# A change to a kernel

A Trainium2 kernel in Tile. Each change is traced through the code before it is run; then its result is given, and at the end why.

## The inputs

From the reference program:

~~~python
D_MODEL = 1024
BATCH = 1
SEQ = 512
DEPTH = 1
N_HEADS_A = 8
N_KV_HEADS_A = 2
HEAD_DIM_A = 64
IDX_HEADS = 8
IDX_DIM = 64
TOPK_MAX = 256
Q_BLOCK = 128
CONV_CH = 512
CONV_WIDTH = 31
N_MEM = 256
MEM_HEADS = 4
MEM_HEAD_DIM = 128
N_BRANCHES = 3
N_GROUPS = 4
EXPERTS_PER_GROUP = 8
N_EXPERTS = N_GROUPS * EXPERTS_PER_GROUP
TOP_K_INNER = 2
D_FF_EXPERT = 256
ROPE_THETA = 10000.0
EPS = 1e-6
SPLIT_SIZES = (
    N_HEADS_A * HEAD_DIM_A,
    N_KV_HEADS_A * HEAD_DIM_A,
    N_KV_HEADS_A * HEAD_DIM_A,
    IDX_HEADS * IDX_DIM,
    IDX_DIM,
    IDX_HEADS,
    2 * CONV_CH,
    MEM_HEADS * MEM_HEAD_DIM,
    N_BRANCHES * D_MODEL,
)
IN_COLS = sum(SPLIT_SIZES)
kernel_name = "hybrid_dsa_conformer_memory_hiermoe"
_drawn_inputs = setup_inputs
def setup_inputs(seed: int = 0) -> dict:
    key = jax.random.key(seed)
    ks = jax.random.split(key, 28)
    f32 = jnp.float32
    L = DEPTH
    def nrm(k, shape, fan_in):
        return jax.random.normal(k, shape, f32) * (fan_in ** -0.5)
    def gain(k, shape):
        return 1.0 + 0.05 * jax.random.normal(k, shape, f32)
    def small(k, shape, s):
        return s * jax.random.normal(k, shape, f32)
    return {
        "x": jax.random.normal(ks[0], (BATCH, SEQ, D_MODEL), f32),
        "mem": jax.random.normal(ks[1], (BATCH, N_MEM, D_MODEL), f32),
        "g_mix": gain(ks[2], (L, D_MODEL)),
        "w_in": nrm(ks[3], (L, D_MODEL, IN_COLS), D_MODEL),
        "b_gate": small(ks[4], (L, N_BRANCHES * D_MODEL), 0.02),
        "g_qa": gain(ks[5], (L, HEAD_DIM_A)),
        "g_ka": gain(ks[6], (L, HEAD_DIM_A)),
        "g_idx_k": gain(ks[7], (L, IDX_DIM)),
        "conv_w": nrm(ks[8], (L, CONV_WIDTH, 1, CONV_CH), CONV_WIDTH),
        "conv_b": small(ks[9], (L, CONV_CH), 0.02),
        "ln_g": gain(ks[10], (L, CONV_CH)),
        "ln_b": small(ks[11], (L, CONV_CH), 0.02),
        "g_mem": gain(ks[12], (L, D_MODEL)),
        "w_mem_kv": nrm(ks[13], (L, D_MODEL, 2 * MEM_HEADS * MEM_HEAD_DIM), D_MODEL),
        "g_qm": gain(ks[14], (L, MEM_HEAD_DIM)),
        "g_km": gain(ks[15], (L, MEM_HEAD_DIM)),
        "w_br_a": nrm(ks[16], (L, N_HEADS_A * HEAD_DIM_A, D_MODEL), N_HEADS_A * HEAD_DIM_A),
        "w_br_b": nrm(ks[17], (L, CONV_CH, D_MODEL), CONV_CH),
        "w_br_m": nrm(ks[18], (L, MEM_HEADS * MEM_HEAD_DIM, D_MODEL), MEM_HEADS * MEM_HEAD_DIM),
        "w_o": nrm(ks[19], (L, D_MODEL, D_MODEL), D_MODEL),
        "g_ffn": gain(ks[20], (L, D_MODEL)),
        "w_rg": nrm(ks[21], (L, D_MODEL, N_GROUPS), D_MODEL),
        "b_rg": small(ks[22], (L, N_GROUPS), 0.01),
        "w_re": nrm(ks[23], (L, D_MODEL, N_EXPERTS), D_MODEL),
        "b_re": small(ks[24], (L, N_EXPERTS), 0.01),
        "w_up": nrm(ks[25], (L, N_EXPERTS, D_MODEL, 2 * D_FF_EXPERT), D_MODEL),
        "w_down": nrm(ks[26], (L, N_EXPERTS, D_FF_EXPERT, D_MODEL), D_FF_EXPERT),
    }
def setup_inputs(seed=0):
    import zlib
    import numpy as np
    out = dict(_drawn_inputs(seed))
    spreads = {}
    factors = {'b_gate': 6.985,
     'g_qa': 3.334,
     'g_ka': 4.107,
     'ln_b': 11.698,
     'g_mem': 3.831,
     'g_qm': 5.763,
     'g_km': 5.743,
     'b_rg': 10.811,
     'b_re': 14.3,
     'conv_b': 6.149,
     'ln_g': 4.329,
     'g_ffn': 3.533}
    for name, (base, spread) in spreads.items():
        noise = np.random.default_rng([zlib.crc32(name.encode()), seed]).standard_normal(out[name].shape)
        drawn = base * np.exp(spread * noise) if base else spread * noise
        out[name] = __import__('jax').numpy.asarray(drawn.astype(out[name].dtype))
    for name, factor in factors.items():
        out[name] = (out[name] * factor).astype(out[name].dtype)
    return out
~~~

## The kernel

This version passes the check below. Parts that the changes do not touch are left out, as marked.

~~~python
from contextlib import ExitStack
import numpy as np
import concourse.bass as bass
import concourse.tile as tile
from concourse import mybir
F32 = mybir.dt.float32
F32R = mybir.dt.float32r
F16 = mybir.dt.float16
BF16 = mybir.dt.bfloat16
I32 = mybir.dt.int32
U32 = mybir.dt.uint32
AF = mybir.ActivationFunctionType
ALU = mybir.AluOpType
AX = mybir.AxisListType
PSUM = bass.MemoryType.PSUM
DRAM = bass.MemoryType.DRAM
P = 128
D = 1024
S = 512
NT = S // P
KD = D // P
NH = 8
HD = 64
CC = 512
CW = 31
NM = 256
MH = 4
NG = 4
EPG = 8
NE = 32
FF = 256
NW = NE // 2
CAP = 64
EPS = 1e-6
BIG = 1.0e30
GONE = -3.0e38
NPRE = 4
JX = 9
def pair(j):
    e = (j // EPG) * 2 * EPG + j % EPG
    return e, e + EPG
TURN = list(range(NPRE, NW)) + list(range(NPRE))
TURN.insert(TURN.index(JX) + 2, NW)
EARLY = [e for j in TURN[:NPRE] for e in pair(j)]
ENGS = (mybir.EngineType.Pool, mybir.EngineType.Activation, mybir.EngineType.PE,
        mybir.EngineType.DVE, mybir.EngineType.SP)
C_OFF = {}
# ... lines 48 to 52 left out
C_KEEP = C_OFF["ident"][0]
C_COLS = _n
S_OFF = {}
# ... lines 56 to 61 left out
S_COLS = _n
W_KEYS = ([(n, c) for c in range(4) for n in ("cg", "ca", "qm")] + [(n, k) for n in ("kv", "wo") for k in range(KD)]
          + [("pj", b, c) for b in range(3) for c in range(4)] + [("gt", b, c) for b in range(3) for c in range(8)]
          + [("rkv", i) for i in range(3)] + [(n, i) for n in ("rqi", "rqa") for i in range(4)])
RING = 3
RING_A = 9
RING_B = 6
SPLIT = 3
RINGS = (("w3", RING_B), ("w1", RING_A), ("ot", 4), ("mg", 4), ("w", RING), ("wh", SPLIT), ("wl", SPLIT), ("xc", 2),
         ("hw", 3), ("hx", 2), ("wg", 1), ("s5", 2))
CONV_LOW = 1500
TOPK_LOW = 900
def build(nc, tc, I, O, dbg=None):
    V, A, G, T, SY = nc.vector, nc.scalar, nc.gpsimd, nc.tensor, nc.sync
    es = ExitStack()
    with es:
        cpool = es.enter_context(tc.tile_pool(name="cpool", bufs=1))
        wpool = es.enter_context(tc.tile_pool(name="wpool", bufs=RING))
        spool = es.enter_context(tc.tile_pool(name="spool", bufs=SPLIT))
        mpool = es.enter_context(tc.tile_pool(name="mpool", bufs=1))
        dpool = es.enter_context(tc.tile_pool(name="dpool", bufs=1, space=DRAM))
        h2d = dpool.tile([S, D], F32, name="h2d")
        def mark(label):
            if dbg and hasattr(dbg, "mark"):
                dbg.mark(label)
        xt0 = [mpool.tile([P, D], F32, name=f"x{t}", tag="mg", bufs=4) for t in range(NT)]
        p1a, p1b, pps = ExitStack(), ExitStack(), ExitStack()
        hp = es.enter_context(tc.tile_pool(name="hp", bufs=1, side="right"))
        bp = p1b.enter_context(tc.tile_pool(name="bp", bufs=1, side="right"))
        gp = p1a.enter_context(tc.tile_pool(name="gp", bufs=1))
        cst = cpool.tile([P, C_KEEP], F32, name="cst")
        csg = gp.tile([P, C_COLS - C_KEEP], F32, name="csg")
        sm = gp.tile([P, S_COLS], F32, name="sm")
        A.dma_start(sm[:, 0:2 * KD], I["sm"][:, 0:2 * KD])
        C = {k: cst[:, a:b] if b <= C_KEEP else csg[:, a - C_KEEP:b - C_KEEP] for k, (a, b) in C_OFF.items()}
        Q = {k: sm[:, a:b] for k, (a, b) in S_OFF.items()}
        ident = C["ident"]
        identr = cpool.tile([P, P], F32R, name="identr")
        tri16 = cpool.tile([P, 2 * P], BF16, name="tri16")
        nhalf = cpool.tile([P, 16], F32, name="nhalf")
        G.memset(nhalf, -0.5)
        def small(name, n, dt=F32, tag="small", bufs=16):
            return cpool.tile([P, n], dt, name=name, tag=tag, bufs=bufs)
        def split_into(wh, wl, w):
            A.copy(wh, w)
            V.tensor_sub(wl, w, wh.bitcast(F32))
        def raw_w(*key):
            w = wpool.tile([P, 1024], F32, name="w", tag="w")
            SY.dma_start(w, I["wp"][W_KEYS.index(key)])
            return w
        def split_w(w, n=1024):
            wh = spool.tile([P, 1024], F32R, name="wh", tag="wh")
            wl = spool.tile([P, 1024], F32R, name="wl", tag="wl")
            split_into(wh[:, :n], wl[:, :n], w[:, :n])
            return wh, wl
        def next_w(*key, n=1024):
            return split_w(raw_w(*key), n)
        def rsqrt(out, src, mul, add):
            V.tensor_scalar(out, src, mul, add, op0=ALU.mult, op1=ALU.add)
            G.tensor_tensor(out, out, nhalf[:, :out.shape[1]], op=ALU.pow)
        def evac_split(hi, lo, ps, scale=None):
            if scale is None:
                A.copy(hi, ps)
                V.tensor_sub(lo, ps, hi.bitcast(F32))
            else:
                A.activation(hi, ps, AF.Copy, scale=scale)
                V.scalar_tensor_tensor(lo, ps, scale, hi.bitcast(F32), op0=ALU.mult, op1=ALU.subtract)
        def mm3(ps, ah, al, bh, bl, first, last):
            T.matmul(ps, ah, bh, start=first, stop=False)
            T.matmul(ps, ah, bl, start=False, stop=False)
            T.matmul(ps, al, bh, start=False, stop=last)
        pp = pps.enter_context(tc.tile_pool(name="pp", bufs=1, space=PSUM))
        def mmt(name="mm"):
            return pp.tile([P, 512], F32, name=name, tag="mm", bufs=3)
        def pvt(name="pv"):
            return pp.tile([P, 512], F32, name=name, tag="pv", bufs=1)
        def sct(name="sc"):
            return pp.tile([P, 512], F32, name=name, tag="sc", bufs=2)
        def trt(dt=F32):
            return pp.tile([P, 512], dt, name="tr", tag="tr", bufs=2)
        BUFS = dict(A=8, B=8, gt=8, y=4, pt=5, ph=2, pl=2, ms=4)
        def g2(tag, name, dt=F32, shape=(P, 512)):
            pool = bp if tag in ("A", "B") else gp
            return pool.tile(list(shape), dt, name=name, tag=tag, bufs=BUFS[tag])
        def h_pairs(name):
            hi, lo = [], []
            for k in range(KD):
                if k >= 3:
                    x2 = hp.tile([P, 1024], F32R, name=f"{name}{k}", tag="hw" if k < 6 else "hx", bufs=3 if k < 6 else 2)
                    hi.append(x2[:, 0:512])
                    lo.append(x2[:, 512:1024])
                    continue
                tags = ("xh", "xl") if k < 2 else ("th", "ah")
                hi.append(hp.tile([P, 512], F32R, name=f"{name}h{k}", tag=tags[0], bufs=2 if k < 2 else 1))
                lo.append(hp.tile([P, 512], F32R, name=f"{name}l{k}", tag=tags[1], bufs=2 if k < 2 else 1))
            return hi, lo
        def ot_pair(name):
            return [[hp.tile([P, 2, S], F32R, name=f"{name}{v}{i}", tag="ot", bufs=4) for i in range(2)] for v in "hl"]
        conv_w = gp.tile([P, 4 * CW], F32, name="conv_wh")
        bgate = gp.tile([P, 24], F32, name="bgate")
        lng = gp.tile([P, 8], F32, name="lng")
        gqk = gp.tile([P, 1], F32, name="gqk")
        b_r = cpool.tile([P, 36], F32, name="b_r")
        gwr = cpool.tile([P, KD * 36], F32, name="gwr")
        def rope_tables(g, name):
            t = gp.tile([P, NT, 4, 32], F32, name=name)
            cos = C["cos"].rearrange("p (t d) -> p t d", t=NT)
            sin = C["sin"].rearrange("p (t d) -> p t d", t=NT)
            g1 = g[:, None, 0:32].to_broadcast([P, NT, 32])
            g2_ = g[:, None, 32:64].to_broadcast([P, NT, 32])
            V.tensor_mul(t[:, :, 0, :], cos, g1)
            V.tensor_mul(t[:, :, 1, :], sin, g2_)
            V.tensor_mul(t[:, :, 2, :], cos, g2_)
            V.tensor_mul(t[:, :, 3, :], sin, g1)
            return t
        def sum_sq(ss, xt, on_act, tag="ms"):
            junk = g2(tag, "junk", BF16, (P, D))
            if on_act:
                A.activation(junk, xt, AF.Square, accum_out=ss)
            else:
                V.tensor_tensor_reduce(junk, xt, xt, scale=1.0, scalar=0.0, op0=ALU.mult, op1=ALU.add, accum_out=ss)
        mark("mem kv")
        kv_raw = [raw_w("kv", 0)]
        mx = [hp.tile([P, D], F32, name=f"m{i}", tag=("hx", "hw")[i // 2], bufs=2 + i // 2) for i in range(4)]
        SY.dma_start(mx[0], I["memt"][0])
        kv_raw.append(raw_w("kv", 1))
        SY.dma_start(mx[1], I["memt"][1])
        SY.dma_start(csg[:, 0:P], I["cst"][:, C_KEEP:C_KEEP + P])
        kv_raw.append(raw_w("kv", 2))
        mh = [g2("A", f"mh{k}", F32R) for k in range(4)]
        ml = [g2("A", f"ml{k}", F32R) for k in range(4)]
# ... lines 193 to 197 left out
        def transpose_x():
            for k in range(KD):
                ps = (trt if k % 2 == 0 else sct)()
                for t in range(NT):
                    T.transpose(ps[:, t * P:(t + 1) * P], xn[2 * t + k // 4][:, (k % 4) * P:(k % 4 + 1) * P], ident)
                evac_split(hh[k], hl[k], ps, Q["g_mix"][:, k:k + 1])
# ... lines 204 to 257 left out
        ident = identr.bitcast(F32)
        def cm_unit(ps, wh, wl, rh=None, rl=None, parts=1):
            rh, rl = rh or hh, rl or hl
            n = len(rh)
            for i in range(parts):
                for a, b in ((wh, rh), (wl, rh), (wh, rl)):
                    for k in range(i * n // parts, (i + 1) * n // parts):
                        T.matmul(ps, a[:, k * P:(k + 1) * P], b[k], start=(a is wh and b is rh and k == 0),
                                 stop=(b is rl and k == n - 1))
        mark("conv")
        U = [gp.tile([P, CW - 1 + S], F32, name=f"u{c}", tag="u", bufs=4) for c in range(4)]
        Y = [None] * 4
        def conv_tap(c, j):
            w = conv_w[:, c * CW + j:c * CW + j + 1]
            if j == 0:
                Y[c] = g2("y", f"y{c}")
                V.tensor_scalar(Y[c], U[c][:, 0:S], w, Q["conv_b"][:, c:c + 1], op0=ALU.mult, op1=ALU.add)
            else:
                V.scalar_tensor_tensor(Y[c], U[c][:, j:j + S], w, Y[c], op0=ALU.mult, op1=ALU.add)
# ... lines 277 to 303 left out
        QM, PM = {}, {}
# ... lines 305 to 344 left out
        def mem_s2(h):
            pts = PM.pop(h)
            pv = pvt("pvm")
            for b in range(2):
                ps = trt()
                for t in range(NT):
                    o = (t % 2) * 256 + b * P
                    T.transpose(ps[:, t * P:(t + 1) * P], pts[t // 2][:, o:o + P], ident)
                ph, pl = g2("ph", "pmh", F32R), g2("pl", "pml", F32R)
                evac_split(ph, pl, ps)
                mm3(pv, vmh[b][:, h * P:(h + 1) * P], vml[b][:, h * P:(h + 1) * P], ph, pl, b == 0, b == 1)
            evac_split(omh[h // 2][:, h % 2, :], oml[h // 2][:, h % 2, :], pv)
        def gate_unit(b, c):
            ps = mmt("gate")
            cm_unit(ps, *next_w("gt", b, c))
            t = g2("gt", "gt")
            A.activation(t, ps, AF.Tanh, scale=0.5, bias=bgate[:, b * 8 + c:b * 8 + c + 1])
            return t
        MG = [None] * 4
        def merged(c):
            if MG[c // 2] is None:
                MG[c // 2] = mpool.tile([P, 1024], F32, name=f"mg{c // 2}", tag="mg", bufs=4)
            return MG[c // 2][:, (c % 2) * 512:(c % 2 + 1) * 512]
        def proj_units(b, gates, oh, ol, post=None):
            for c2 in range(4):
                for i in range(2):
                    c = 2 * c2 + i
                    if len(gates) <= c:
                        gates.append(gate_unit(b, c))
                wh, wl = next_w("pj", b, c2)
                for i in range(2):
                    c = 2 * c2 + i
                    ps = mmt("proj")
                    cm_unit(ps, wh[:, i * 512:(i + 1) * 512], wl[:, i * 512:(i + 1) * 512],
                            [oh[k // 2][:, k % 2, :] for k in range(4)], [ol[k // 2][:, k % 2, :] for k in range(4)], 2)
                    g = gates[c]
                    if MG[c // 2] is None or b == 2:
                        V.scalar_tensor_tensor(merged(c), g, 1.0, ps, op0=ALU.add, op1=ALU.mult)
                    else:
                        V.scalar_tensor_tensor(g, g, 1.0, ps, op0=ALU.add, op1=ALU.mult)
                        V.tensor_add(merged(c), merged(c), g)
# ... lines 386 to 389 left out
        for h in range(MH + 1):
            if h < MH:
                mem_s1(h)
            if h + 1 < MH:
                qm_unit(h + 1)
            elif len(gm) < 4:
                gm.append(gate_unit(2, len(gm)))
            if h >= 1:
                mem_s2(h - 1)
            if len(gm) < 4 and h > 0:
                gm.append(gate_unit(2, len(gm)))
        mark("A proj")
        def tm_group(cols, per, tiles, raws):
            ps = [mmt(f"tm{t}") if i < 3 else pvt(f"tm{t}") for i, t in enumerate(tiles)]
            k = 0
            while k < KD:
                nk = min(per, KD - k)
                wh, wl = next_w(raws, k // per, n=nk * cols)
                for j in range(nk):
                    for i, t in enumerate(tiles):
                        mm3(ps[i][:, 0:cols], hh[k][:, t * P:(t + 1) * P], hl[k][:, t * P:(t + 1) * P],
                            wh[:, j * cols:(j + 1) * cols], wl[:, j * cols:(j + 1) * cols], k == 0, k == KD - 1)
                    k += 1
            out = []
            for i, t in enumerate(tiles):
                r = g2("pt", raws)
                A.copy(r[:, 0:cols], ps[i][:, 0:cols])
                out.append(r)
            return out
        tq = rope_tables(Q["g_qa"], "tq")
# ... lines 420 to 439 left out
        wix = gp.tile([P, 32], F32, name="wix")
# ... lines 441 to 493 left out
        QI = {}
# ... lines 495 to 500 left out
        def idx_scores(t):
            n = (t + 1) * P
            sc = gp.tile([P, CW - 1 + S], F32, name=f"score{t}", tag="u", bufs=4)[:, 0:n]
# ... lines 504 to 519 left out
        def topk(t):
            with tc.high_priority(offset=-TOPK_LOW):
                for r in range(16):
                    v8 = small(f"v8{t}", 8, tag="v8", bufs=4)
                    V.max(v8, sel[t])
                    V.match_replace(sel[t], v8, sel[t], GONE)
                V.tensor_scalar(sel[t], sel[t], GONE * 0.5, -BIG, op0=ALU.is_gt, op1=ALU.mult)
# ... lines 527 to 532 left out
        rsa = gp.tile([P, 32], F32, name="rsa")
        raws = tm_group(512, 2, range(NT), "rqa")
        QA = {}
# ... lines 536 to 577 left out
        PA = {}
# ... lines 579 to 626 left out
        for n in range(len(steps) + 1):
            if n < len(steps):
                a_s1(*steps[n])
            if 0 < n < len(steps):
                ga.append(gate_unit(0, len(ga)))
            if n >= 1:
                a_s2(*steps[n - 1])
        ga.append(gate_unit(0, len(ga)))
        mark("proj A")
        proj_units(0, ga, oah, oal)
# ... lines 637 to 645 left out
        ea = es.enter_context(tc.tile_pool(name="ea", bufs=1, reuse_waits="tile"))
        rp = es.enter_context(tc.tile_pool(name="rp", bufs=1, side="right", reuse_waits="tile"))
        at_pos = {}
        def expert_at(e):
            return nc.values_load(ordi[0:1, e:e + 1], engines=(mybir.EngineType.SP,), min_val=0, max_val=NE - 1,
                                  skip_runtime_bounds_check_because="an index of 32 values")
        def chunk(e, c):
            if e in EARLY:
                return I["we"][e, c]
            if e not in at_pos:
                at_pos[e] = expert_at(e)
            return I["we"][bass.ds(at_pos[e], 1), c].rearrange("o p n -> (o p) n")
        seq = []
        for j, last in zip(TURN + [None], [None] + TURN):
            if j is not None and j != NW:
                seq += [(e, c) for c in range(3) for e in pair(j)]
            if last is not None and last != NW:
                seq += [(e, 4 + f) for f in range(2) for e in pair(last)]
            if j is not None and j != NW:
                seq += [(e, 3) for e in pair(j)]
        pools = dict(ot=hp, hw=hp, hx=hp, w3=rp, xc=rp, w1=ea, w=wpool, wh=spool, wl=spool, s5=ea, wg=ea, mg=mpool)
        slots = [tag for tag, n in RINGS for _ in range(n)]
        bufs = {tag: slots.count(tag) for tag in slots}
        fetched, used = [], [0]
        def fetch(count, behind=None):
            for n in range(len(fetched), min(len(fetched) + count, len(seq))):
                tag = slots[n % len(slots)]
                w = pools[tag].tile([P, 1024], F32, name="we", tag=tag, bufs=bufs[tag])
                if behind is not None and tag == "s5":
                    G.tensor_copy(w[:, 0:1], behind[:, 0:1])
                e, c = seq[n]
                SY.dma_start(w, chunk(e, c))
                fetched.append(w)
        def expert_raw(e, c):
            n = used[0]
            assert seq[n] == (e, c)
            used[0] += 1
            if len(fetched) <= n:
                fetch(n + 1 - len(fetched))
            w, fetched[n] = fetched[n], None
            return w
        def eat(tag, name, bufs=1, dt=F32):
            return ea.tile([P, 1024], dt, name=name, tag=tag, bufs=bufs)
        x_v = I["xt"].rearrange("k p n -> p k n")
        X = []
        for c in range(KD // 2):
            xt = rp.tile([P, 2, S], F32, name=f"xr{c}", tag="xc", bufs=2)
            SY.dma_start(xt, x_v[:, 2 * c:2 * c + 2])
            X.append(xt)
        wo_raw = [raw_w("wo", c) for c in range(KD)]
        gB = eat("wg", "gB")
        A.dma_start(gB, I["gf"].to_broadcast([P, D]))
        out_v = O["out"][0:S, :].rearrange("(t p) d -> p t d", p=P)
        h2d_v = h2d.rearrange("(t p) d -> p t d", p=P)
        fetch(RING_B + RING_A + 4 + 4)
        lg = sct("lg")
        zz = eat("s4a", "zz")
        G.memset(zz[:, 0:148], 0.0)
        T.matmul(lg[:, 0:148], zz[:, 0:P], zz[:, 0:148], start=True, stop=False)
        lists = pvt("lists")
        def back(c, xs):
            ps = trt()
            for t in range(NT):
                T.transpose(ps[:, t * P:(t + 1) * P], xs[:, t * P:(t + 1) * P], ident)
            ys = eat("s5", "x1t", 2)
            if c < KD - 2:
                A.activation(xs[:, 512:1024], ps, AF.Square)
                V.reduce_sum(sqs[:, :, c], xs[:, 512:1024].rearrange("p (t d) -> p t d", t=NT), axis=AX.X)
            A.copy(ys[:, 0:512], ps)
            g = gB[:, None, c * P:(c + 1) * P].to_broadcast([P, NT, P])
            V.tensor_mul(ys[:, 512:1024].rearrange("p (t d) -> p t d", t=NT), ps.rearrange("p (t d) -> p t d", t=NT), g)
            y3 = ys.rearrange("p (s t d) -> p s t d", s=2, t=NT)
            (SY if c >= KD - 2 else A).dma_start(h2d_v[:, :, c * P:(c + 1) * P], y3[:, 1])
            A.dma_start(out_v[:, :, c * P:(c + 1) * P], y3[:, 0])
        sqs = ea.tile([P, NT, KD], F32, name="sqs")
        XS = [None] * KD
        def logits(c):
            xs = XS[c]
            for t in range(NT):
                T.matmul(lg[:, t * 36:(t + 1) * 36], xs[:, t * P:(t + 1) * P], gwr[:, c * 36:(c + 1) * 36],
                         start=False, stop=False)
                if c >= KD - 2:
                    T.matmul(lg[:, 144 + t:145 + t], xs[:, 512 + t * P:512 + (t + 1) * P], C["ones"][:, 0:1],
                             start=False, stop=(c == KD - 1 and t == NT - 1))
            return xs
        for c in range(KD):
            ps = mmt("wo")
            wh, wl = split_w(wo_raw[c])
            for k in range(KD):
                if c >= 1 and k == 4:
                    back(c - 1, logits(c - 1))
                mm3(ps, wh[:, k * P:(k + 1) * P], wl[:, k * P:(k + 1) * P], mgh[k], mgl[k], k == 0, k == KD - 1)
            xs = eat(("s4a", "s4b")[c % 2], "x1c", 1 + c % 2)
            V.tensor_add(xs[:, 0:512], ps, X[c // 2][:, c % 2])
            if c >= KD - 2:
                A.activation(xs[:, 512:1024], xs[:, 0:512], AF.Square)
            XS[c] = xs
        sq7 = small("sq7", NT)
        V.reduce_sum(sq7, sqs[:, :, 0:KD - 2], axis=AX.X)
        V.tensor_scalar(sq7, sq7, 1.0 / D, EPS, op0=ALU.mult, op1=ALU.add)
        xs = logits(KD - 1)
        back(KD - 1, xs)
        def busy_pe(n, x, w=ident):
            junk = mmt("junk")
            for _ in range(n):
                T.matmul(junk, w, x, start=True, stop=True)
        busy_pe(5, xs[:, 512:1024])
        fetch(RING + 2 * SPLIT + 2)
        mark("router")
        scr, taken = eat("wg", "scratch"), [0]
        def r3(name, *dims, at=None, dt=F32):
            n = int(np.prod(dims))
            if at is None:
                at = taken[0]
                taken[0] += n
            assert at + n <= 1024
            t_ = scr[:, at:at + n]
            if dt is not F32:
                t_ = t_.bitcast(dt)
            ax = " ".join(f"a{i}" for i in range(len(dims)))
            return t_, t_.rearrange(f"p ({ax}) -> p {ax}", **{f"a{i}": d_ for i, d_ in enumerate(dims)})
        rs = small("rsx", NT)
        V.scalar_tensor_tensor(rs, lg[:, 144:144 + NT], 1.0 / D, sq7, op0=ALU.mult, op1=ALU.add)
        G.tensor_tensor(rs, rs, nhalf[:, 0:NT], op=ALU.pow)
        _, L = r3("lgs", NT, 36)
# ... lines 771 to 776 left out
        _, pr = r3("pr", NT, NG)
        pm = small("pm", NT)
        V.scalar_tensor_tensor(pr, d4, 0.0, C["pri"][:, None, :].to_broadcast([P, NT, NG]), op0=ALU.is_equal, op1=ALU.mult)
        V.reduce_max(pm, pr, axis=AX.X)
# ... lines 781 to 790 left out
        _, oh = r3("oh", NT, 2, NE)
        V.tensor_tensor(oh, C["iota32"][:, None, None, :].to_broadcast([P, NT, 2, NE]),
                        i8[:, :, 0:2, None].to_broadcast([P, NT, 2, NE]), op=ALU.is_equal)
        i8f2 = cpool.tile([P, NT, 2], F32, name="picks")
        V.tensor_copy(i8f2, i8[:, :, 0:2])
        WS = ea.tile([P, NT * NE], BF16, name="wsum")
        V.tensor_add(WS.rearrange("p (t e) -> p t e", t=NT), oh[:, :, 0, :], oh[:, :, 1, :])
        R = sct("rank")
# ... lines 799 to 801 left out
        V16 = ea.tile([P, 2 * NT, NE], F16, name="slot_tok")
        V.tensor_mul(V16.rearrange("p (t k) e -> p t k e", t=NT), oh,
                     C["tok"][:, :, None, None].to_broadcast([P, NT, 2, NE]))
        SLOT = cpool.tile([P, 2 * NT], F32, name="slot")
        rk_at = taken[0]
        _, rk = r3("rk", NT, 2, NE)
# ... lines 808 to 810 left out
        def one_hot(rt, sl):
            V.tensor_tensor(rt[:, 0:2 * NT * CAP].rearrange("p (i s) -> p i s", s=CAP),
                            C["iota"][:, None, 0:CAP].to_broadcast([P, 2 * NT, CAP]),
                            sl[:, :, None].to_broadcast([P, 2 * NT, CAP]), op=ALU.is_equal)
        def list_mm(ps, rt, val):
            for i in range(2 * NT):
                for h in range(2):
                    T.matmul(ps[h * CAP:(h + 1) * CAP], rt[:, i * CAP:(i + 1) * CAP], val(i, h),
                             start=(i == 0), stop=(i == 2 * NT - 1))
        V16v = V16.rearrange("p n (q h i) -> p n h q i", q=2, h=2)
        def token_lists(ps, rt):
            list_mm(ps[:, 0:NW].rearrange("p (q i) -> p q i", q=2), rt, lambda i, h: V16v[:, i, h])
        def slot_tokens(ps, pool, tag, n=NW):
            idx = pool.tile([P, n], I32, name=tag + "idx")
            V.tensor_scalar_add(idx, ps[:, 0:n], float(S))
            return idx
        def slot_scales(ps, pool, tag, n=NW):
            hr = pool.tile([P, n], F32, name=tag + "hr")
            V.tensor_copy(hr, ps[:, 0:n])
            wt = pool.tile([P, n], F32, name=tag + "wt")
            V.tensor_mul(wt, ps[:, n:2 * n], hr)
            return hr, wt
        RB = eat("s4b", "soh16", 2).bitcast(F16)
        one_hot(RB, SLOT)
        token_lists(lists, RB)
        first = slot_tokens(lists, ea, "f")
# ... lines 837 to 846 left out
        V.reduce_sum(se, e4, axis=AX.X)
        w2 = cpool.tile([P, NT, 2], F32, name="w2")
# ... lines 849 to 854 left out
        eq = es.enter_context(tc.tile_pool(name="eq", bufs=1, space=PSUM, reuse_waits="tile"))
        def ht(tag, name, dt=F32):
            return hp.tile([P, 512], dt, name=name, tag=tag, bufs=2 if tag in ("xh", "xl") else 1)
# ... lines 858 to 860 left out
        def gather(j, ix, col=None):
            col = j if col is None else col
            G.indirect_dma_start(out=xg[j % len(xg)].bitcast(F32), out_offset=None, in_=h2d,
                                 in_offset=bass.IndirectOffsetOnAxis(ap=ix[:, col:col + 1], axis=0),
                                 bounds_check=S - 1, oob_is_err=False)
        XT = {}
        def order_experts():
            k8 = small("k8", 8)
            V.max(k8, key)
            most2, busyf = cpool.tile([P, 16], U32, name="most2"), small("busyf", 2)
            V.max_index(most2[:, 0:8], k8, key)
            V.tensor_copy(busyf[:, 0:1], most2[:, 0:1])
            g2x, gk = small("g2x", 2), small("gk", NE, tag="key", bufs=4)
            V.scalar_tensor_tensor(gk, C["iota32"], busyf[:, 0:1], C["grp"], op0=ALU.is_equal, op1=ALU.mult)
            V.reduce_max(g2x[:, 0:1], gk, axis=AX.X)
            other, k8b = small("other", NE, tag="key", bufs=4), small("k8b", 8)
            V.tensor_scalar(other, C["grp"], g2x[:, 0:1], -1024.0, op0=ALU.is_equal, op1=ALU.mult)
            V.tensor_add(other, other, key)
            V.max(k8b, other)
            V.max_index(most2[:, 8:16], k8b, other)
            V.tensor_copy(busyf[:, 1:2], most2[:, 8:9])
            V.scalar_tensor_tensor(gk, C["iota32"], busyf[:, 1:2], C["grp"], op0=ALU.is_equal, op1=ALU.mult)
            V.reduce_max(g2x[:, 1:2], gk, axis=AX.X)
            turn, dx = small("turn", 2), small("dx", 1)
            V.tensor_scalar(turn[:, 0:1], g2x[:, 0:1], 3.0, None, op0=ALU.is_equal)
            V.tensor_scalar(turn[:, 1:2], g2x[:, 1:2], 2.0, turn[:, 0:1], op0=ALU.is_equal, op1=ALU.max)
            V.tensor_sub(dx, busyf[:, 1:2], busyf[:, 0:1])
            V.tensor_mul(dx, dx, turn[:, 1:2])
            V.tensor_add(H2[:, 0:1], busyf[:, 0:1], dx)
            V.tensor_sub(H2[:, 1:2], busyf[:, 1:2], dx)
            ok, dd = cpool.tile([P, 2], F32, name="stays"), small("dd", 2)
            lk = small("lk", 2 * NE, tag="lk", bufs=1)
            V.tensor_copy(ORD, C["iota32"])
            for h in range(2):
                V.scalar_tensor_tensor(lk[:, h * NE:(h + 1) * NE], C["iota32"], H2[:, h:h + 1], C["late"], op0=ALU.is_equal, op1=ALU.mult)
            V.reduce_max(ok, lk.rearrange("p (h e) -> p h e", h=2), axis=AX.X)
            for h in range(2):
                V.scalar_tensor_tensor(dd[:, h:h + 1], H2[:, h:h + 1], -float(pair(JX)[h]), ok[:, h:h + 1], op0=ALU.add, op1=ALU.mult)
            for h in range(2):
                V.tensor_scalar_mul(lk[:, h * NE:(h + 1) * NE], lk[:, h * NE:(h + 1) * NE], dd[:, h:h + 1])
                V.tensor_sub(ORD, ORD, lk[:, h * NE:(h + 1) * NE])
                x = pair(JX)[h]
                V.tensor_add(ORD[:, x:x + 1], ORD[:, x:x + 1], dd[:, h:h + 1])
            V.tensor_copy(ordi, ORD)
            xr, far = small("xr", 12), small("far", 2)
            V.tensor_scalar(far, ok, C["far"], None, op0=ALU.mult)
            V.scalar_tensor_tensor(far, H2, 6.0 * P, far, op0=ALU.mult, op1=ALU.add)
            for h in range(2):
                V.tensor_scalar(xr[:, 6 * h:6 * h + 6], C["rows"], far[:, h:h + 1], None, op0=ALU.add)
            V.tensor_copy(xrow, xr)
        H2 = cpool.tile([P, 2], F32, name="h2x")
        ORD = cpool.tile([P, NE], F32, name="order")
        ordi = cpool.tile([P, NE], I32, name="ordi")
        xrow = cpool.tile([P, 12], I32, name="xrow")
        VT = ea.tile([P, 2 * NT, 2, NE], F32, name="slot_val")
        VTv = VT.rearrange("p n a (q h i) -> p n h a q i", q=2, h=2)
        def scale_lists(ps, rt):
            list_mm(ps[:, 0:2 * NW].rearrange("p (a q i) -> p a q i", a=2, q=2), rt, lambda i, h: VTv[:, i, h])
        def place():
            oht = hp.tile([P, 512], F32, name="oht", tag="ah", bufs=1)
# ... lines 921 to 926 left out
            lists = eq.tile([P, 512], F32, name="lists2", tag="dn", bufs=2)
# ... lines 928 to 932 left out
            RT = eat("s4b", "soh", 2)
            one_hot(RT, SLOT)
            scales = eq.tile([P, 512], F32, name="scales", tag="dn", bufs=2)
            scale_lists(scales, RT)
            return (midx,) + slot_scales(scales, cpool, "m")
        mxi = cpool.tile([P, NW + 1], I32, name="mxi")
        SLOT2 = cpool.tile([P, 2 * NT], F32, name="slot2")
        def further():
# ... lines 941 to 949 left out
            X16 = cpool.tile([P, 2 * NT, 2], F16, name="xtok")
            V.tensor_mul(X16.rearrange("p (t k) h -> p t k h", t=NT), mk,
                         C["tok"][:, :, None, None].to_broadcast([P, NT, 2, 2]))
            XV = cpool.tile([P, 2 * NT, 2, 2], F32, name="xval")
# ... lines 954 to 956 left out
            XB = eat("s4b", "soh16x", 2).bitcast(F16)
            one_hot(XB, beyond)
            extra = eq.tile([P, FF], F32, name="extra", tag="at", bufs=2)
            list_mm(extra[:, 0:1], XB, lambda i, h: X16[:, i, h:h + 1])
            xl = (slot_tokens(extra, cpool, "x", 1),)
            XR = eat("s4b", "sohx", 2)
            one_hot(XR, beyond)
            extra = eq.tile([P, FF], F32, name="extra2", tag="at", bufs=2)
            list_mm(extra[:, 0:2], XR, lambda i, h: XV[:, i, h, :])
            xl += slot_scales(extra, cpool, "x", 1)
            cn = eq.tile([P, FF], F32, name="count2", tag="at", bufs=2)
# ... lines 968 to 980 left out
        def window_x(j, hold=None):
            xt = [ht("xh", "xt"), ht("xl", "xt")]
            for i in range(2):
                ps = eq.tile([P, 512], F32R, name="xtr", tag="tr", bufs=2)
                for k in range(4):
                    o = (4 * i + k) * P
                    T.transpose(ps[:, k * P:(k + 1) * P], xg[j % len(xg)][:, o:o + P], identr)
                (A.copy if i or j == 0 else V.tensor_copy)(xt[i], ps.bitcast(F32))
            return xt
        acts = ht("th", "acts")
        def activate(ps, lst, j, col=None):
            col = j if col is None else col
            hr, wt = lst[1][:, col:col + 1], lst[2][:, col:col + 1]
            ac = acts[:, (j % 2) * FF:(j % 2 + 1) * FF]
            A.activation(ac, ps[:, 0:FF], AF.Silu, scale=hr)
            V.scalar_tensor_tensor(ac, ps[:, FF:2 * FF], wt, ac, op0=ALU.mult, op1=ALU.mult)
            return ac
        def scatter(j, yp, ix, col=None):
            col = j if col is None else col
            y = eat("s4b", "y", 2)
            A.copy(y[:, 0:512], yp[0])
            V.tensor_copy(y[:, 512:1024], yp[1])
            G.indirect_dma_start(out=O["out"], out_offset=bass.IndirectOffsetOnAxis(ap=ix[:, col:col + 1], axis=0),
                                 in_=y, in_offset=None, bounds_check=S - 1, oob_is_err=False, compute_op=ALU.add)
        def up(xt, c, ws, ps):
            for i in range(2):
                k = 2 * c + i
                o = (k % 4) * P
                for h in range(2):
                    T.matmul(ps[h * CAP:(h + 1) * CAP], xt[k // 4][:, o + h * CAP:o + (h + 1) * CAP],
                             ws[h][:, i * 512:(i + 1) * 512], start=(k == 0), stop=(k == KD - 1))
        def act_t(ac, j):
            pt = eq.tile([P, FF], F32, name="atr", tag="at", bufs=2)
            for f in range(2):
                T.transpose(pt[:, f * P:(f + 1) * P], ac[:, f * P:(f + 1) * P], ident)
            at = acth[:, (j % 2) * FF:(j % 2 + 1) * FF]
            V.tensor_copy(at, pt)
            return at
        def down(at, f, ws, yp):
            for n in range(2):
                for h in range(2):
                    T.matmul(yp[n][h * CAP:(h + 1) * CAP], at[:, f * P + h * CAP:f * P + (h + 1) * CAP],
                             ws[h][:, n * 512:(n + 1) * 512], start=(f == 0), stop=(f == 1))
        def lists_of(b):
            j = TURN[b]
            return (xlist, 0) if j == NW else (mlist, j)
        def fill(b):
            if b <= NW:
                lst, col = ((first,), TURN[b]) if b < NPRE else lists_of(b)
                gather(b, lst[0], col)
        we_rows = I["we"].rearrange("e c p n -> (e c p) n")
        def again(c):
            for h in range(2):
                G.indirect_dma_start(out=kept[c][h], out_offset=None, in_=we_rows,
                                     in_offset=bass.IndirectOffsetOnAxis(ap=xrow[:, 6 * h + c:6 * h + c + 1], axis=0),
                                     bounds_check=NE * 6 * P - 1, oob_is_err=False)
        kept = {}
        def weights(b, c):
            j = TURN[b]
            if j == NW:
                return kept[c]
            ws = [expert_raw(e, c) for e in pair(j)]
            if j == JX:
                kept[c] = ws
            return ws
        def down_all(b):
            yp = [eq.tile([P, 512], F32, name=f"dn{n}", tag="dn", bufs=2) for n in range(2)]
            for f in range(2):
                down(AT[b], f, weights(b, 4 + f), yp)
            if TURN[b] == JX:
                for f in range(2):
                    again(4 + f)
            lst, col = lists_of(b)
            scatter(b, yp, lst[0], col)
        AC, AT = {}, {}
        fill(0)
        fill(1)
        fetch(len(slots) - len(fetched), first)
        XT[0] = window_x(0)
        order_experts()
        fill(2)
        for b in range(NW + 1):
            ps = eq.tile([P, 512], F32, name="up", tag="up", bufs=2)
            for c in range(4):
# ... lines 1065 to 1069 left out
                if c == 2:
                    if b >= 1:
                        AT[b - 1] = act_t(AC.pop(b - 1), b - 1)
                    if b + 1 <= NW:
                        XT[b + 1] = window_x(b + 1)
# ... lines 1075 to 1077 left out
                up(XT[b], c, weights(b, c), ps)
            if TURN[b] == JX:
                for c in range(4):
                    again(c)
            lst, col = lists_of(b)
            AC[b] = activate(ps, lst, b, col)
        AT[NW] = act_t(AC.pop(NW), NW)
        down_all(NW)
        mark("overflow")
        def value(i):
            return nc.values_load(mxi[0:1, i:i + 1], min_val=0, max_val=S,
                                  skip_runtime_bounds_check_because="a count of at most 512 tokens")
        def extra_windows(j, sl):
            ids = [expert_at(e) for e in pair(j)]
            with tc.For_i(0, S // CAP - 1, 1):
                V.tensor_scalar_add(sl, sl, -float(CAP))
                ps = eq.tile([P, 512], F32, name="lists2", tag="tr", bufs=2)
                rb = eat("wg", "soh16o").bitcast(F16)
                one_hot(rb, sl)
                token_lists(ps, rb)
                idx = slot_tokens(ps, ea, "o")
                ro = eat("wg", "soh2")
                ps = eq.tile([P, 512], F32, name="scales2", tag="tr", bufs=2)
                one_hot(ro, sl)
                scale_lists(ps, ro)
                lst = (idx,) + slot_scales(ps, ea, "o")
                gather(j, lst[0])
                xt = window_x(j)
                ps = eq.tile([P, 512], F32, name="up", tag="up", bufs=2)
                def chunks(c):
                    ws = []
                    for e in ids:
                        w = rp.tile([P, 1024], F32, name="w3", tag="w3", bufs=RING_B)
                        SY.dma_start(w, I["we"][bass.ds(e, 1), c].rearrange("o p n -> (o p) n"))
                        ws.append(w)
                    return ws
                for c in range(4):
                    up(xt, c, chunks(c), ps)
                at = act_t(activate(ps, lst, j), j)
                yp = [eq.tile([P, 512], F32, name=f"dn{n}", tag="dn", bufs=2) for n in range(2)]
# ... lines 1118 to 1128 left out
def layout(x, mem, g_mix, w_in, b_gate, g_qa, g_ka, g_idx_k, conv_w, conv_b, ln_g, ln_b, g_mem, w_mem_kv,
           g_qm, g_km, w_br_a, w_br_b, w_br_m, w_o, g_ffn, w_rg, b_rg, w_re, b_re, w_up, w_down):
    f = lambda a: np.ascontiguousarray(np.asarray(a))
    w_in = f(w_in)[0]
    wk = w_in.reshape(KD, P, -1).transpose(1, 0, 2)
    def cm(cols):
        return wk[:, :, cols].reshape(P, 1024)
    ch = {}
    wkv = f(w_mem_kv)[0].reshape(KD, P, 1024)
    wo = f(w_o)[0].reshape(KD, P, 1024).transpose(1, 0, 2)
    for c in range(4):
        ch["cg", c] = cm(slice(1864 + c * P, 1864 + (c + 1) * P))
        ch["ca", c] = cm(slice(1352 + c * P, 1352 + (c + 1) * P))
        ch["qm", c] = cm(slice(2376 + c * P, 2376 + (c + 1) * P))
    for k in range(KD):
        ch["kv", k] = wkv[k]
        ch["wo", k] = wo[:, :, k * P:(k + 1) * P].reshape(P, 1024)
    for b, w in enumerate((w_br_a, w_br_b, w_br_m)):
        w = f(w)[0].reshape(4, P, 4, 2, P).transpose(2, 1, 3, 0, 4)
        for c in range(4):
            ch["pj", b, c] = w[c].reshape(P, 1024)
        for c in range(8):
            ch["gt", b, c] = cm(slice(2888 + b * 1024 + c * P, 2888 + b * 1024 + (c + 1) * P))
    def tm(name, idx, per):
        w = np.concatenate([wk[:, :, a:b] for a, b in idx], axis=2)
        for i, k in enumerate(range(0, KD, per)):
            c = w[:, k:k + per].reshape(P, -1)
            if c.shape[1] < 1024:
                c = np.concatenate([c, np.zeros((P, 1024 - c.shape[1]), np.float32)], axis=1)
            ch[name, i] = c
    tm("rkv", [(512, 640), (1280, 1344), (640, 768), (1344, 1352)], 3)
    tm("rqi", [(768, 1280)], 2)
    tm("rqa", [(0, 512)], 2)
    wp = np.stack([ch[k] for k in W_KEYS])
    up = f(w_up)[0].reshape(NE, 4, 2, P, 512).transpose(0, 1, 3, 2, 4).reshape(NE, 4, P, 1024)
    dn = f(w_down)[0].reshape(NE, 2, P, 1024)
    we = np.ascontiguousarray(np.concatenate([up, dn], axis=1))
    def col(a, n):
        return f(a)[0].reshape(n, P).T
    def row(a):
        a = f(a)[0]
        return np.broadcast_to(a, (P, a.shape[0]))
    cw = f(conv_w)[0][:, 0, :].reshape(CW, 4, P).transpose(2, 1, 0).reshape(P, 4 * CW)
    wr = np.concatenate([f(w_rg)[0], f(w_re)[0]], axis=1).reshape(KD, P, 36).transpose(1, 0, 2).reshape(P, -1)
    parts = dict(g_mix=col(g_mix, KD), g_mem=col(g_mem, KD), b_gate=col(b_gate, 24), conv_b=col(conv_b, 4),
                 ln_g=col(ln_g, 4), ln_b=col(ln_b, 4), g_qm=col(g_qm, 1), g_km=col(g_km, 1), conv_w=cw,
                 g_qa=row(g_qa), g_k=np.concatenate([row(g_ka), row(g_ka), row(g_idx_k)], axis=1),
                 g_ffn=col(g_ffn, KD), b_r=np.concatenate([row(b_rg), row(b_re)], axis=1), w_r=wr, pad=np.zeros((P, 1), np.float32))
    sm = np.ascontiguousarray(np.concatenate([parts[k] for k in S_OFF], axis=1).astype(np.float32))
    x, mem = f(x)[0], f(mem)[0]
    return dict(x=x.reshape(NT, P, D), xt=np.ascontiguousarray(x.T).reshape(KD, P, S), mem=mem.reshape(2, P, D),
                memt=np.ascontiguousarray(mem.T.reshape(2, 4, P, 256).transpose(0, 2, 1, 3)).reshape(2, P, D), wp=wp, we=we, sm=sm,
                gf=f(g_ffn), cst=constants())
def constants():
    p = np.arange(P)
    inv = (10000.0 ** (-np.arange(32) / 32.0)).astype(np.float32)
    ang = (np.arange(S, dtype=np.float32)[:, None] * inv[None, :]).astype(np.float32)
    parts = dict(
        ident=np.eye(P), tri=(p[:, None] < p[None, :]), ones=np.ones((P, P)),
        iota=np.broadcast_to(p[None, :], (P, P)), diag=np.where(p[None, :] <= p[:, None], 0.0, -BIG),
# ... lines 1189 to 1198 left out
def kernel(**inputs):
    import concourse.bacc as bacc
    from concourse.bass_utils import run_bass_kernel_spmd
    arrays = {f"in_{k}": v for k, v in layout(**inputs).items()}
    nc = bacc.Bacc("TRN2", target_bir_lowering=False, num_devices=1)
    I = {k[3:]: nc.dram_tensor(k, v.shape, mybir.dt.from_np(v.dtype), kind="ExternalInput").ap()
         for k, v in arrays.items()}
    O = {"out": nc.dram_tensor("out", (S, D), F32, kind="ExternalOutput").ap()}
    with tile.TileContext(nc) as tc:
        build(nc, tc, I, O)
    r = run_bass_kernel_spmd(nc, [arrays], core_ids=[0])
    return r.results[0]["out"].reshape(1, S, D)
~~~

## The check

Each version is built for the chip and then run in the instruction-level simulator with its race detector on. The run must end, and the outputs must be finite and agree with the reference within bounds. A version can fail by a data race, a semaphore race, a deadlock, NaN or inf, wrong values, a read of memory that it has not written, or a refusal by the build. The simulator fills memory that was never written with NaN and refuses most reads of bytes that still belong to an earlier tile. Tile gives a tile its slot at its first write; tiles of one tag take their slots in the order in which the code first writes them, while other ready work may be reordered; a deadlock over slots is found when the kernel is built. The race detector takes semaphore waits and drains, with what follows from them, as order. Queue order serves between TensorE's matmuls and transposes, except in the row-tile case below; on another engine it does not order a compute instruction's write after an earlier compute instruction's read, whatever the distance. It also counts as data races, when nothing orders them, two engines on one PSUM bank and 32-partition quadrant, reads included; two matmuls from different row tiles of one tiling mode into one bank and quadrant; and two Pool instructions in which different Q7 cores both read or both write the same 16 partitions, the cores being counted from each operand's start partition. A wait on an engine's compute instruction covers its earlier compute instructions. Most reads of SBUF or PSUM bytes last written under another tensor's name are refused, padding included.

## Change 1, to the kernel above

~~~diff
--- before.py
+++ after.py
@@ -64,11 +64,13 @@
           + [("pj", b, c) for b in range(3) for c in range(4)] + [("gt", b, c) for b in range(3) for c in range(8)]
           + [("rkv", i) for i in range(3)] + [(n, i) for n in ("rqi", "rqa") for i in range(4)])
 RING = 3
-RING_A = 9
-RING_B = 6
 SPLIT = 3
-RINGS = (("w3", RING_B), ("w1", RING_A), ("ot", 4), ("mg", 4), ("w", RING), ("wh", SPLIT), ("wl", SPLIT), ("xc", 2),
-         ("hw", 3), ("hx", 2), ("wg", 1), ("s5", 2))
+NFREE = 3
+POOLED = 23
+SLOTS = (["wn"] * NFREE + ["w3"] * 6 + ["w1"] * 6 + ["wx"] * 3 + ["ot"] * 4 + ["mg"] * 4
+         + ["w"] * RING + ["wh", "wl", "xc", "wh", "wl", "wh", "wl"]
+         + ["hw"] * 3 + ["hx"] * 2 + ["xc", "wg", "s5", "s5"])
+AHEAD = 10
 CONV_LOW = 1500
 TOPK_LOW = 900
 def build(nc, tc, I, O, dbg=None):
@@ -158,7 +160,7 @@
         def ot_pair(name):
             return [[hp.tile([P, 2, S], F32R, name=f"{name}{v}{i}", tag="ot", bufs=4) for i in range(2)] for v in "hl"]
         conv_w = gp.tile([P, 4 * CW], F32, name="conv_wh")
-        bgate = gp.tile([P, 24], F32, name="bgate")
+        bgate = cpool.tile([P, 24], F32, name="bgate")
         lng = gp.tile([P, 8], F32, name="lng")
         gqk = gp.tile([P, 1], F32, name="gqk")
         b_r = cpool.tile([P, 36], F32, name="b_r")
@@ -398,6 +400,11 @@
                 mem_s2(h - 1)
             if len(gm) < 4 and h > 0:
                 gm.append(gate_unit(2, len(gm)))
+        first_we = []
+        for i in range(NFREE):
+            w = cpool.tile([P, 1024], F32, name="we", tag="wn", bufs=NFREE)
+            SY.dma_start(w, I["we"][pair(TURN[0])[i % 2], i // 2])
+            first_we.append(w)
         mark("A proj")
         def tm_group(cols, per, tiles, raws):
             ps = [mmt(f"tm{t}") if i < 3 else pvt(f"tm{t}") for i, t in enumerate(tiles)]
@@ -663,10 +670,10 @@
                 seq += [(e, 4 + f) for f in range(2) for e in pair(last)]
             if j is not None and j != NW:
                 seq += [(e, 3) for e in pair(j)]
-        pools = dict(ot=hp, hw=hp, hx=hp, w3=rp, xc=rp, w1=ea, w=wpool, wh=spool, wl=spool, s5=ea, wg=ea, mg=mpool)
-        slots = [tag for tag, n in RINGS for _ in range(n)]
+        pools = dict(wn=cpool, ot=hp, hw=hp, hx=hp, w3=rp, xc=rp, w1=ea, wx=ea, w=wpool, wh=spool, wl=spool, s5=ea, wg=ea, mg=mpool)
+        slots = SLOTS
         bufs = {tag: slots.count(tag) for tag in slots}
-        fetched, used = [], [0]
+        fetched, used = list(first_we), [0]
         def fetch(count, behind=None):
             for n in range(len(fetched), min(len(fetched) + count, len(seq))):
                 tag = slots[n % len(slots)]
@@ -674,7 +681,7 @@
                 if behind is not None and tag == "s5":
                     G.tensor_copy(w[:, 0:1], behind[:, 0:1])
                 e, c = seq[n]
-                SY.dma_start(w, chunk(e, c))
+                (G if n < NFREE + POOLED else SY).dma_start(w, chunk(e, c))
                 fetched.append(w)
         def expert_raw(e, c):
             n = used[0]
@@ -697,17 +704,19 @@
         A.dma_start(gB, I["gf"].to_broadcast([P, D]))
         out_v = O["out"][0:S, :].rearrange("(t p) d -> p t d", p=P)
         h2d_v = h2d.rearrange("(t p) d -> p t d", p=P)
-        fetch(RING_B + RING_A + 4 + 4)
+        fetch(12)
         lg = sct("lg")
         zz = eat("s4a", "zz")
-        G.memset(zz[:, 0:148], 0.0)
+        held = {"s4b": eat("s4b", "x1c", 2), "s5": eat("s5", "x1t", 2)}
+        fetch(POOLED - 12)
+        V.memset(zz[:, 0:148], 0.0)
         T.matmul(lg[:, 0:148], zz[:, 0:P], zz[:, 0:148], start=True, stop=False)
         lists = pvt("lists")
         def back(c, xs):
             ps = trt()
             for t in range(NT):
                 T.transpose(ps[:, t * P:(t + 1) * P], xs[:, t * P:(t + 1) * P], ident)
-            ys = eat("s5", "x1t", 2)
+            ys = held.pop("s5", None) or eat("s5", "x1t", 2)
             if c < KD - 2:
                 A.activation(xs[:, 512:1024], ps, AF.Square)
                 V.reduce_sum(sqs[:, :, c], xs[:, 512:1024].rearrange("p (t d) -> p t d", t=NT), axis=AX.X)
@@ -735,7 +744,7 @@
                 if c >= 1 and k == 4:
                     back(c - 1, logits(c - 1))
                 mm3(ps, wh[:, k * P:(k + 1) * P], wl[:, k * P:(k + 1) * P], mgh[k], mgl[k], k == 0, k == KD - 1)
-            xs = eat(("s4a", "s4b")[c % 2], "x1c", 1 + c % 2)
+            xs = held.pop("s4b") if c == 1 else eat(("s4a", "s4b")[c % 2], "x1c", 1 + c % 2)
             V.tensor_add(xs[:, 0:512], ps, X[c // 2][:, c % 2])
             if c >= KD - 2:
                 A.activation(xs[:, 512:1024], xs[:, 0:512], AF.Square)
@@ -750,7 +759,7 @@
             for _ in range(n):
                 T.matmul(junk, w, x, start=True, stop=True)
         busy_pe(5, xs[:, 512:1024])
-        fetch(RING + 2 * SPLIT + 2)
+        fetch(AHEAD)
         mark("router")
         scr, taken = eat("wg", "scratch"), [0]
         def r3(name, *dims, at=None, dt=F32):
@@ -1107,7 +1116,7 @@
                 def chunks(c):
                     ws = []
                     for e in ids:
-                        w = rp.tile([P, 1024], F32, name="w3", tag="w3", bufs=RING_B)
+                        w = rp.tile([P, 1024], F32, name="w3", tag="w3", bufs=6)
                         SY.dma_start(w, I["we"][bass.ds(e, 1), c].rearrange("o p n -> (o p) n"))
                         ws.append(w)
                     return ws
@@ -1200,7 +1209,7 @@
     import concourse.bacc as bacc
     from concourse.bass_utils import run_bass_kernel_spmd
     arrays = {f"in_{k}": v for k, v in layout(**inputs).items()}
-    nc = bacc.Bacc("TRN2", target_bir_lowering=False, num_devices=1)
+    nc = bacc.Bacc("TRN2", target_bir_lowering=False, num_devices=1, dynamic_dma_scratch_size=4096)
     I = {k[3:]: nc.dram_tensor(k, v.shape, mybir.dt.from_np(v.dtype), kind="ExternalInput").ap()
          for k, v in arrays.items()}
     O = {"out": nc.dram_tensor("out", (S, D), F32, kind="ExternalOutput").ap()}
~~~

### Trace

1. The hunks, in diff order.
 - Constants: `RINGS`, `RING_A` and `RING_B` go. `SLOTS`, `NFREE = 3`, `POOLED = 23` and `AHEAD = 10` come. Tags `wn` and `wx` are new.
 - `bgate` moves from `gp` to `cpool` (96 bytes per partition).
 - `first_we`: three `cpool` tiles, tag `wn`, loaded on the SP queue before "A proj".
 - `pools`, `slots = SLOTS`, `fetched = list(first_we)`.
 - `fetch`: the weight DMA goes to `G` where `n < 26`, otherwise to `SY`.
 - `fetch(12)`, then `held` tiles, then `fetch(POOLED - 12)`; the memset of `zz` moves from `G` to `V`.
 - `back` and the `wo` loop take the held `s5` and `s4b` tiles.
 - `fetch(AHEAD)` replaces `fetch(RING + 2 * SPLIT + 2)`.
 - `bufs=6` replaces `RING_B` in `chunks`.
 - `dynamic_dma_scratch_size=4096` is passed to `Bacc`.

2. The slot counts. The old list is 6+9+4+4+3+3+3+2+3+2+1+2 = 42. The new one is `wn` 3, `w3` 6 (9), `w1` 6 (15), `wx` 3 (18), `ot` 4 (22), `mg` 4 (26), `w` 3 (29), the seven `wh/wl/xc` entries (36), `hw` 3 (39), `hx` 2 (41), and `xc, wg, s5, s5` (45). So there are 45 slots, three more than before. `slots.count` gives `xc` 2, `wh` 3, `wl` 3, `s5` 2, which agree with the other `bufs` arguments of those tags.

3. Do the first three tiles hold what the consumer expects? `TURN` is 4..10, then 16 inserted at index 5+2 = 7, then 11..15, 0..3. `pair(4)` is (4, 12). The new loop loads (4,0), (12,0), (4,1). `seq` starts `(e, c) for c in range(3) for e in pair(j)`: (4,0), (12,0), (4,1). The contents match, and `assert seq[n] == (e, c)` still runs over the same indices.

4. Which experts fall to the Pool queue? n = 3..25. For turn 4 the sequence has 6+0+2 = 8 entries (0..7). Turn 5 has 6+4+2 = 12 (8..19). Turn 6 has 12 (20..31). All entries up to 25 are of pairs 4, 5 and 6, and `EARLY` holds the pairs of 4, 5, 6, 7. `chunk` therefore returns `I["we"][e, c]`, a static address, so no SP register reaches a Pool DMA. A plain HBM to SBUF load of float32 into float32 is legal on that queue.

5. Can the Pool queue be blocked by slots whose release needs Pool? The `ot` and `mg` tiles are read by the "proj A" work and the merge. In `wo` and `back` the printed code issues nothing on `G` now that the memset has gone to `V`. The next printed Pool compute is `G.tensor_tensor(rs, rs, nhalf[:, 0:NT], op=ALU.pow)`, after those. No circle shows in the printed lines; the merge lines 637 to 645 are left out.

6. The held tiles. `eat("s4b", "x1c", 2)` and `eat("s5", "x1t", 2)` make tiles early, but a slot comes at the first write. The first `s4b` write is `V.tensor_add(xs[:, 0:512], ...)` at c = 1, and `held.pop("s4b")` is taken exactly there. The later ones, c = 3, 5, 7, follow in code order. The first `s5` write is in `back(0)`, which pops the held one; `back(1)` on makes its own, and the fetched `s5` tiles come after `back(7)`. First-write order equals creation order.

7. `V.memset(zz[:, 0:148], 0.0)` writes SBUF float32, which the Vector engine may do. The matmul reads `zz[:, 0:P]` and `zz[:, 0:148]`, all inside those 148 columns. Tile supplies the wait.

8. `bgate` keeps its name, and its readers are the gate units. Its write is in left-out lines; only the pool changes, so it stays written through that name. The space totals cannot be formed from the printed lines; `wn` adds 12 KiB per partition, and the scratch argument evidently takes 12 KiB off the 16 KiB carveout that the Trainium skill's SBUF page names.

9. The fetch counts, by hand. `fetched` starts at 3. `fetch(12)` covers 3..14 (`w3`, `w1`) and gives 15. `fetch(11)` covers 15..25 (`wx`, `ot`, `mg`) and gives 26. `fetch(10)` covers 26..35 (`w` and the seven mixed slots) and gives 36. Then `fetch(len(slots) - len(fetched), first)` has count 9, covering n = 36..44.

10. Is every one of 36..44 an early expert? Turn 7 with last 6 occupies 32..43: pairs (7, 15) and the downs of (6, 14). Entry 44 opens turn 8. `pair(8)` is e = (8 // 8) * 16 + 0 = 16, and 24. So `seq[44]` is (16, 0), and 16 is not in `EARLY` = 4, 12, 5, 13, 6, 14, 7, 15. The old list ended at n = 41, within the 44 early entries; the new one goes one past them.

11. What does `chunk(16, 0)` do at that moment? It runs `at_pos[e] = expert_at(e)`, which is `nc.values_load(ordi[0:1, e:e + 1], engines=(mybir.EngineType.SP,), ...)`, a read of `ordi[0:1, 16:17]`. The name exists by then, since `ordi = cpool.tile([P, NE], I32, name="ordi")` stands above. Who has written it? The only printed writer is `V.tensor_copy(ordi, ORD)` inside `order_experts`. The calls are:
`fetch(len(slots) - len(fetched), first)`, `XT[0] = window_x(0)`, `order_experts()`.
The fetch comes first. `ordi` has had no write when its element 16 is read, so Tile records no read-after-write on the copy; the later copy would even be ordered behind this read.

12. Can a left-out line fill `ordi` earlier? It is created just after the body of `order_experts`, and the printed top-level lines between there and the fetch are tile creations, definitions, `acts`, `kept` and `AC, AT`. The omissions in that stretch lie inside `place` and `further`, which the printed lines do not call before the fetch. Nothing there closes the question.

13. The consequences. The load takes bytes never written under that name into the SP register; the bounds check is skipped by `skip_runtime_bounds_check_because`. The register then addresses `I["we"]`, and `at_pos[16]` keeps it for the remaining chunks of expert 16. The unwritten read itself comes before any wrong value or out-of-range address.

14. Weighing. The Pool queue, the held tiles and the three early loads hold up where printed. The off-by-one between 45 slots and 44 statically addressed chunks is certain on every schedule, since the sole printed write of `ordi` comes after the read. The forecast is a refused read of unwritten memory at the load of `ordi[0:1, 16:17]`; a refusal while building over the same read is the lesser possibility.

Verdict before the run: it reads memory that it has not written, or goes out of bounds (chance of passing: 4 in 100).

### Result

The version read memory that it had not written, or went out of bounds.

~~~text
RuntimeError: Attempt to read data for sbuf tensor ordi_4855 (id: 778) accessed memory that's uninitialized
~~~

## Trying a fix

Steps 10 and 11 found it: `ordi_4855` is the tile `ordi`, loaded for `seq[44]` before `order_experts()` fills it. Stopping the early fetch at 44 chunks and issuing the last behind `order_experts()` supplies that write while keeping all 45 slots filled ahead.

~~~diff
--- before.py
+++ after.py
@@ -1065,7 +1065,8 @@
         fill(0)
         fill(1)
-        fetch(len(slots) - len(fetched), first)
+        fetch(len(slots) - len(fetched) - 1, first)
         XT[0] = window_x(0)
         order_experts()
+        fetch(len(slots) - len(fetched), first)
         fill(2)
         for b in range(NW + 1):
~~~

The early call now covers n = 36..43, all in `EARLY`; n = 44 follows `V.tensor_copy(ordi, ORD)` in code, so Tile orders the SP load behind it. Both `s5` tiles keep their order and their copy from `first`. The SP queue waits for the routing there, with no printed circle. A later fault of the Pool loads, the smaller scratch or a left-out fetch in the loop could still show; passing is likelier. Chance of passing: 77 in 100.

The patched version passed the check.

The run confirms the cause and the order given to entry 44; the patched version was not run on a chip. The patch cures the fault: Tile can now tie the load of `ordi` to its write. It gives up only the early issue of that one chunk, which now waits for `order_experts()`. No other printed place needs mending. The Pool loads, the held tiles and the smaller scratch passed only together, and none was tested alone.

## Why change 1 failed

For most reads, bytes of SBUF or PSUM must be written, under their own name, before they are read; the check states this rule. Tile draws a dependency from accesses in code order, so a write that comes later in the code cannot supply an earlier read. Before the change the count of 42 slots stopped the same line at `seq[41]`, inside the first 44 entries of `seq`, all of which have static addresses.

By the code, a chip would meet this fault too: the SP register takes stale bytes with the runtime bounds check skipped.

The trace in hindsight. The forecast was right, and steps 10 and 11 decided it. The recounts (45 slots, 26 and 36 fetched, 9 in the last call) hold. The 44 of step 14 counts the static chunks at the head of `seq`; four more, the down chunks of experts 7 and 15, come after entry 44. Step 12 is false in its list of the top-level lines before the fetch: it leaves out the calls `fill(0)` and `fill(1)`, which gather into `xg` and do not write `ordi`, so the conclusion stands. Its "lie inside `place` and `further`" was a guess about left-out lines, since the unprinted creation of `acth` must lie in some cut; the message settles that nothing had written those bytes. Step 8's "evidently takes 12 KiB off" was also a guess. The trace named no second fault, and the patched version passed with the rest of the change in place, so no other part of it failed the check.

To carry over. When a prefetch ring grows, count how many entries at the head of its sequence can be addressed without a runtime index, and check that every fetch issued before that index is written stops within them.
